# Two-layer encoder with feed-forward, pooling, differential and cross attention, and gating

A Trainium2 kernel in Tile, and a series of changes to it. Each change is traced through the code, then its result is given.

The kernel runs six stages, a feed-forward, a mixing and a second feed-forward stage for each of two layers, on 256 rows held as two chunks of 128 partitions. Weights stream through `raw` by DMA; ScalarE and VectorE split each unit into a high and a low part (`wh`, `wl`), and TensorE adds three products per pair in PSUM banks tagged `acc`, `ma` and `mb`. The mixing stage builds pooled, differential-attention and cross-attention branches in `yh` and `yl`, gates them with twelve sigmoid tiles and projects the result. Data order comes from tracked tile accesses; slots come from pools in which the tiles of one tag are first written in code order. `issue_after` adds edges without data; many of them make transposes or PV matmuls wait for a chosen matmul that stands later in the code, so that TensorE stays filled.

## The inputs

The reference program's inputs, by name, type and shape:

~~~text
x: float32 [1, 256, 1024]
mem: float32 [1, 256, 1024]
positions: int32 [1, 256]
ffn1_pre_g: float32 [2, 1024]
ffn1_w_up: float32 [2, 1024, 5632]
ffn1_w_down: float32 [2, 2816, 1024]
ffn1_post_g: float32 [2, 1024]
mix_pre_g: float32 [2, 1024]
w_in: float32 [2, 1024, 2048]
pool_w: float32 [2, 4, 64, 64]
pool_scale: float32 [2, 256]
da_lambda_q1: float32 [2, 64]
da_lambda_k1: float32 [2, 64]
da_lambda_q2: float32 [2, 64]
da_lambda_k2: float32 [2, 64]
da_subln_g: float32 [2, 128]
mem_norm_g: float32 [2, 1024]
w_mem_kv: float32 [2, 1024, 512]
w_gate: float32 [2, 1024, 3072]
b_gate: float32 [2, 3072]
w_br_pool: float32 [2, 256, 1024]
w_br_da: float32 [2, 512, 1024]
w_br_ca: float32 [2, 256, 1024]
w_out: float32 [2, 1024, 1024]
mix_post_g: float32 [2, 1024]
ffn2_pre_g: float32 [2, 1024]
ffn2_w_up: float32 [2, 1024, 5632]
ffn2_w_down: float32 [2, 2816, 1024]
ffn2_post_g: float32 [2, 1024]
~~~

## The kernel

This version passes the check below.

~~~python
import math
from contextlib import ExitStack
import concourse.bass as bass
import concourse.tile as tile
from concourse import mybir
from concourse.masks import make_identity
from concourse._compat import with_exitstack
F32 = mybir.dt.float32
F32R = mybir.dt.float32r
BF16 = mybir.dt.bfloat16
I32 = mybir.dt.int32
AF = mybir.ActivationFunctionType
ALU = mybir.AluOpType
AX = mybir.AxisListType
P = 128
D = 1024
KT = D // P
S = 256
DEPTH = 2
D_FF = 2816
NUP = D_FF // P
NPR = NUP // 2
EPS = 1e-6
MAGIC = 12582912.0
TURN = 6.283185
HEADS = 4
QSCALE = 64 ** -0.5
NGATE = 12
WARM = 28
FINE = 6
T_DOWN = 26
T_UP = 37
T_HID = 12
T_HID_A = 20
T_ROPE = 16
T_DA = (306, 350, 432, 466)
T_PV = (322, 368, 446, 484)
T_LN = (406, 515)
T_CA = (556, 618)
T_CAV = (562, 624)
N_CST = 2 * S + 16 + 80
@with_exitstack
def encoder_kernel(ctx, tc, x_d, mem_d, pos_d, w_d, gains_d, cols_d, lamv_d, poolw_d, cst_d, out_d):
    nc = tc.nc
    PSUM = bass.MemoryType.PSUM
    const = ctx.enter_context(tc.tile_pool(name="const", bufs=1))
    rawp = ctx.enter_context(tc.tile_pool(name="rawp", bufs=3))
    wts = ctx.enter_context(tc.tile_pool(name="wts", bufs=5))
    xts = ctx.enter_context(tc.tile_pool(name="xts", bufs=2))
    hids = ctx.enter_context(tc.tile_pool(name="hids", bufs=12))
    mixp = ctx.enter_context(tc.tile_pool(name="mixp", bufs=1))
    s4 = ctx.enter_context(tc.tile_pool(name="s4", bufs=2))
    s2 = ctx.enter_context(tc.tile_pool(name="s2", bufs=5))
    gbp = ctx.enter_context(tc.tile_pool(name="gbp", bufs=2))
    small = ctx.enter_context(tc.tile_pool(name="small", bufs=8))
    accp = ctx.enter_context(tc.tile_pool(name="accp", bufs=4, space=PSUM))
    mmp = ctx.enter_context(tc.tile_pool(name="mmp", bufs=2, space=PSUM))
    def acc_bank():
        return accp.tile([P, 512], F32, name="acc")
    def ma_bank():
        return mmp.tile([P, 512], F32, name="ma")
    def mb_bank():
        return mmp.tile([P, 512], F32, name="mb")
    def t2(shape=(P, 512), dt=F32):
        return s2.tile(list(shape), dt, name="s2")
    def sm(n):
        return small.tile([P, n], F32, name="sm")
    x = [const.tile([P, D], F32, name=f"x{c}") for c in range(2)]
    def load_x(c):
        for b in range(2):
            fs = slice(b * 512, (b + 1) * 512)
            nc.sync.dma_start(out=x[c][:, fs], in_=x_d[c * P:(c + 1) * P, fs])
    def gain(row):
        g = gbp.tile([P, D], F32, name="gain")
        nc.sync.dma_start(out=g, in_=gains_d[row].partition_broadcast(P))
        return g
    nxt = [0]
    raws = []
    fine = [0]
    def load_unit(parts=1):
        raw = rawp.tile([P, 2048], F32, name="raw")
        n = 2048 // parts
        for i in range(parts):
            nc.sync.dma_start(out=raw[:, i * n:(i + 1) * n], in_=w_d[nxt[0]][:, i * n:(i + 1) * n])
        nxt[0] += 1
        raws.append(raw)
    def next_unit():
        parts = 4 if fine[0] > 0 else 2
        fine[0] -= 1
        if not raws:
            load_unit()
        raw = raws.pop(0)
        h = wts.tile([P, 2048], F32R, name="wh")
        l = wts.tile([P, 2048], F32R, name="wl")
        n = 2048 // parts
        for s in range(parts):
            cs = slice(s * n, (s + 1) * n)
            nc.scalar.copy(out=h[:, cs], in_=raw[:, cs])
            nc.vector.tensor_tensor(out=l[:, cs], in0=raw[:, cs], in1=h.bitcast(F32)[:, cs], op=ALU.subtract)
        return h, l
    mhalf = const.tile([P, 4], F32, name="mhalf")
    nc.gpsimd.memset(mhalf, -0.5)
    ident = const.tile([P, P], F32, name="ident")
    make_identity(nc, ident)
    def issue_after(late, early):
        for i in late:
            tc.add_manual_dep(i.ins, early.ins.name, mybir.DependencyInfo(mybir.DependencyClass.NoSync, mybir.DependencyReason.DATA),
                              reason="issue order")
    def rsqrt(v, n):
        r = sm(n)
        nc.gpsimd.tensor_tensor(out=r, in0=v, in1=mhalf[:, :n], op=ALU.pow)
        return r
    def rstd_of(halves, fold=1.0, between=None):
        s = sm(2)
        for i, h in enumerate(halves):
            junk = small.tile([P, 512], BF16, name="junk", bufs=2)
            nc.scalar.activation(out=junk, in_=h, func=AF.Square, scale=fold / 32.0, accum_out=s[:, i:i + 1])
        v = sm(1)
        var = nc.vector.tensor_scalar(out=v, in0=s[:, 0:1], scalar1=s[:, 1:2], scalar2=fold * fold * EPS, op0=ALU.add, op1=ALU.add)
        if between:
            between(var)
        return rsqrt(v, 1)
    def split(ps, h, l):
        nc.scalar.copy(out=h, in_=ps)
        nc.vector.tensor_tensor(out=l, in0=ps, in1=h.bitcast(F32), op=ALU.subtract)
    def halves(t):
        return [t[:, 0:512], t[:, 512:1024]]
    def xt_pair():
        return xts.tile([P, 2, KT, P], F32R, name="xh"), xts.tile([P, 2, KT, P], F32R, name="xl")
    def pre_norm(c, src, g, xh, xl):
        xn = s4.tile([P, D], F32, name="s4")
        def gained(var):
            for b in range(2):
                fs = slice(b * 512, (b + 1) * 512)
                issue_after([nc.vector.tensor_tensor(out=xn[:, fs], in0=src[b], in1=g[:, fs], op=ALU.mult)], var)
        r = rstd_of(src, 1.0, gained)
        for b in range(2):
            fs = slice(b * 512, (b + 1) * 512)
            nc.vector.tensor_scalar(out=xn[:, fs], in0=xn[:, fs], scalar1=r, scalar2=None, op0=ALU.mult)
        def turn():
            tps = []
            for b in range(2):
                ps = mb_bank()
                for k in range(4):
                    i = 4 * b + k
                    tps.append(nc.tensor.transpose(out=ps[:, k * P:(k + 1) * P], in_=xn[:, i * P:(i + 1) * P], identity=ident))
                pv = ps.rearrange("p (k t) -> p k t", t=P)
                split(pv, xh[:, c, b * 4:b * 4 + 4, :], xl[:, c, b * 4:b * 4 + 4, :])
            return tps
        return turn
    def post_norm(c, banks, g, half_step):
        ts = [t2(), t2()]
        def gained(var):
            for b in range(2):
                nc.vector.tensor_tensor(out=ts[b], in0=banks[b], in1=g[:, b * 512:(b + 1) * 512], op=ALU.mult)
        r = rstd_of(banks, 2.0 if half_step else 1.0, gained)
        for b in range(2):
            fs = slice(b * 512, (b + 1) * 512)
            nc.vector.scalar_tensor_tensor(out=x[c][:, fs], in0=ts[b], scalar=r, in1=x[c][:, fs], op0=ALU.mult, op1=ALU.add)
    def mm3(out, pairs):
        n = 3 * len(pairs)
        done = []
        i = 0
        for (ah, al), (bh, bl) in pairs:
            for lhsT, rhs in ((ah, bh), (ah, bl), (al, bh)):
                done.append(nc.tensor.matmul(out=out, lhsT=lhsT, rhs=rhs, start=(i == 0), stop=(i == n - 1)))
                i += 1
        return done
    def kview(w):
        return w[0].rearrange("p (k m) -> p k m", k=KT), w[1].rearrange("p (k m) -> p k m", k=KT)
    def form_a(out, w, ms, xx):
        wh, wl = kview(w)
        return mm3(out, [((wh[:, k, ms], wl[:, k, ms]), (xx[0][:, :, k, :], xx[1][:, :, k, :])) for k in range(KT)])
    def form_b(out, w, c, xx):
        wh, wl = kview(w)
        return mm3(out, [((xx[0][:, c, k, :], xx[1][:, c, k, :]), (wh[:, k, :], wl[:, k, :])) for k in range(KT)])
    def form_b2(out, lo, hi, c, xx):
        pairs = []
        for i, w in enumerate((lo, hi)):
            wh, wl = (t.rearrange("p (k m) -> p k m", k=4) for t in w)
            pairs += [((xx[0][:, c, 4 * i + k, :], xx[1][:, c, 4 * i + k, :]), (wh[:, k, :], wl[:, k, :])) for k in range(4)]
        return mm3(out, pairs)
    def rows_chunk(c, banks, todo, lhs_of, first, last):
        done = []
        for b in range(2):
            fs = slice(b * 512, (b + 1) * 512)
            for (w, kk) in todo:
                wh = w[0].rearrange("p (k m) -> p k m", k=2)
                wl = w[1].rearrange("p (k m) -> p k m", k=2)
                for k in range(2):
                    ah, al = lhs_of(c, kk, k)
                    for i, (a, ww) in enumerate(((ah, wh), (ah, wl), (al, wh))):
                        done.append(nc.tensor.matmul(
                            out=banks[b], lhsT=a, rhs=ww[:, k, fs],
                            start=(kk == first and k == 0 and i == 0),
                            stop=(kk == last and k == 1 and i == 2),
                        ))
        return done
    def tail(banks, todo, lhs_of, first, last, g_post, half_step, finish):
        for c in range(2):
            done = rows_chunk(c, banks[c], todo, lhs_of, first, last)
            if c == 1 and tps:
                issue_after(tps, done[T_DOWN])
            post_norm(c, banks[c], g_post, half_step)
            tps = finish(c)
        return tps
    def ffn(xx, late, g_post, finish, ahead):
        fine[0] = FINE
        hid = {}
        acc = [[None, None], [None, None]]
        def hid_pair(p):
            hid[p] = (hids.tile([P, 2, 2, P], F32R, name="hid"), hids.tile([P, 2, 2, P], F32R, name="hid"))
            return hid[p]
        def lhs_of(c, kk, k):
            return hid[kk][0][:, c, k, :], hid[kk][1][:, c, k, :]
        def down(p):
            w = next_unit()
            if p == 0:
                for c in range(2):
                    acc[c] = [acc_bank(), acc_bank()]
            for c in range(2):
                rows_chunk(c, acc[c], [(w, p)], lhs_of, 0, NPR - 1)
        ws = [next_unit() for _ in range(4)]
        for p in range(2):
            hid_pair(p)
        done, wait = [], []
        order = [(0, 0), (0, 1), (1, 0), (1, 1)] if late else [(0, 0), (1, 0), (0, 1), (1, 1)]
        for c, p in order:
            ps = ma_bank()
            now = form_b2(ps, ws[2 * p], ws[2 * p + 1], c, xx)
            done += now
            if c == 0 and p == 1 and late:
                issue_after(late, done[T_UP])
            issue_after(wait, now[T_HID])
            wait = []
            sg = t2((P, 2, P))
            nc.scalar.activation(out=sg, in_=ps[:, 0:256].rearrange("p (u m) -> p u m", u=2), func=AF.Silu)
            hn = t2((P, 2, P))
            nc.vector.tensor_tensor(out=hn, in0=ps[:, 256:512].rearrange("p (u m) -> p u m", u=2), in1=sg, op=ALU.mult)
            tp = mb_bank()
            for u in range(2):
                wait.append(nc.tensor.transpose(out=tp[:, u * P:(u + 1) * P], in_=hn[:, u, :], identity=ident))
            tv = tp[:, 0:256].rearrange("p (u t) -> p u t", u=2)
            split(tv, hid[p][0][:, c], hid[p][1][:, c])
        for p in range(2, NPR):
            hh, hl = hid_pair(p)
            pa = ma_bank()
            pb = mb_bank()
            for u in range(2):
                w = next_unit()
                us = slice(u * S, (u + 1) * S)
                now = form_a(pa[:, us], w, slice(0, P), xx)
                now += form_a(pb[:, us], w, slice(P, 2 * P), xx)
                issue_after(wait, now[T_HID_A])
                wait = []
            sg = t2()
            nc.scalar.activation(out=sg, in_=pa, func=AF.Silu)
            hn = t2()
            nc.vector.tensor_tensor(out=hn, in0=pb, in1=sg, op=ALU.mult)
            hv = hn.rearrange("p (u c t) -> p c u t", u=2, c=2)
            split(hv, hh, hl)
            if p - 2 <= NPR - 4:
                down(p - 2)
            if p == 4:
                turns = ahead()
            if p == 6:
                for t in turns:
                    t()
        todo = [(next_unit(), p) for p in range(NPR - 3, NPR)]
        return tail(acc, todo, lhs_of, 0, NPR - 1, g_post, True, finish)
    cst = const.tile([P, N_CST], F32, name="cst")
    colt = const.tile([P, DEPTH * 27], F32, name="colt")
    lamt = const.tile([P, DEPTH * 2], F32, name="lamt")
    lams = const.tile([P, DEPTH * 2], F32, name="lams")
    lamc = const.tile([P, DEPTH], F32, name="lamc")
    gsub = const.tile([P, DEPTH], F32, name="gsub")
    csd = const.tile([P, 2, 16], F32, name="csd")
    snd = const.tile([P, 2, 16], F32, name="snd")
    lam_init = [0.8 - 0.6 * math.exp(-0.3 * l) for l in range(DEPTH)]
    def setup():
        nc.sync.dma_start(out=cst, in_=cst_d)
        nc.sync.dma_start(out=colt, in_=cols_d)
        lv = t2((P, DEPTH, 2, 2, 64))
        nc.sync.dma_start(out=lv.rearrange("p l i j d -> p (l i j d)"), in_=lamv_d.partition_broadcast(P))
        pos_i = const.tile([P, 2], I32, name="pos_i")
        nc.sync.dma_start(out=pos_i, in_=pos_d)
        prod = t2((P, DEPTH, 2, 64))
        nc.vector.tensor_tensor(out=prod, in0=lv[:, :, :, 0, :], in1=lv[:, :, :, 1, :], op=ALU.mult)
        nc.vector.reduce_sum(out=lams, in_=prod.rearrange("p l i d -> p (l i) d"), axis=AX.X)
        pf = sm(2)
        nc.vector.tensor_copy(out=pf, in_=pos_i)
        inv = cst[:, 2 * S:2 * S + 16].rearrange("p (c f) -> p c f", c=2)
        rc = cst[:, 2 * S + 16:2 * S + 96].rearrange("p (j n) -> p j n", j=5)
        ang = t2((P, 2, 8))
        nc.vector.tensor_tensor(out=ang, in0=inv, in1=pf.unsqueeze(2).broadcast_to([P, 2, 8]), op=ALU.mult)
        angf = ang.rearrange("p c f -> p (c f)")
        pieces = t2((P, 3, 16))
        pb = const.tile([P, 2, 16], BF16, name="pb")
        for i in range(2):
            nc.vector.tensor_copy(out=pb[:, i, :], in_=angf)
            nc.vector.tensor_copy(out=pieces[:, i, :], in_=pb[:, i, :])
            nc.vector.tensor_tensor(out=angf, in0=angf, in1=pieces[:, i, :], op=ALU.subtract)
        nc.vector.tensor_copy(out=pieces[:, 2, :], in_=angf)
        pr = t2((P, 3, 5, 16))
        for i in range(3):
            nc.vector.tensor_tensor(out=pr[:, i], in0=rc, in1=pieces[:, i, :].unsqueeze(1).broadcast_to([P, 5, 16]), op=ALU.mult)
        prf = pr.rearrange("p i j n -> p (i j n)")
        tmp = t2((P, 240))
        def fract(t, tm):
            nc.vector.tensor_scalar(out=tm, in0=t, scalar1=MAGIC, scalar2=None, op0=ALU.add)
            nc.vector.tensor_scalar(out=tm, in0=tm, scalar1=-MAGIC, scalar2=None, op0=ALU.add)
            nc.vector.tensor_tensor(out=t, in0=t, in1=tm, op=ALU.subtract)
        fract(prf, tmp)
        turns = const.tile([P, 32], F32, name="turns")
        nc.vector.reduce_sum(out=turns[:, 0:16], in_=pr.rearrange("p i j n -> p n (i j)"), axis=AX.X)
        fract(turns[:, 0:16], tmp[:, 0:16])
        nc.vector.tensor_scalar(out=turns[:, 16:32], in0=turns[:, 0:16], scalar1=0.25, scalar2=None, op0=ALU.add)
        fract(turns[:, 16:32], tmp[:, 16:32])
        tv = turns.rearrange("p (z c f) -> p z c f", z=2, c=2)
        nc.scalar.activation(out=snd[:, :, 8:16], in_=tv[:, 0], func=AF.Sin, scale=TURN)
        nc.scalar.activation(out=snd[:, :, 0:8], in_=tv[:, 0], func=AF.Sin, scale=-TURN)
        nc.scalar.activation(out=csd[:, :, 0:8], in_=tv[:, 1], func=AF.Sin, scale=TURN)
        nc.vector.tensor_copy(out=csd[:, :, 8:16], in_=csd[:, :, 0:8])
    def preload(func, after):
        t = sm(1)
        i = nc.scalar.activation(out=t, in_=mhalf[:, 0:1], func=func)
        if after is not None:
            issue_after([i], after)
        return i
    def softmax_exp(banks, z):
        mx = sm(4)
        for m, b in enumerate(banks):
            nc.vector.reduce_max(out=mx[:, 2 * m:2 * m + 2], in_=b.rearrange("p (h k) -> p h k", h=2), axis=AX.X)
        nm = sm(4)
        nc.vector.tensor_scalar(out=nm, in0=mx, scalar1=-QSCALE, scalar2=None, op0=ALU.mult)
        es = []
        for m, b in enumerate(banks):
            e = t2((P, 2, S))
            for hh in range(2):
                i = 2 * m + hh
                last_exp[0] = nc.scalar.activation(out=e[:, hh, :], in_=b[:, hh * S:(hh + 1) * S], func=AF.Exp,
                                                   scale=QSCALE, bias=nm[:, i:i + 1], accum_out=z[:, i:i + 1])
            es.append(e)
        return es
    last_exp = [None]
    def lambdas():
        nc.scalar.activation(out=lamt, in_=lams, func=AF.Exp)
        for l in range(DEPTH):
            nc.vector.tensor_scalar(out=lamc[:, l:l + 1], in0=lamt[:, 2 * l:2 * l + 1], scalar1=lamt[:, 2 * l + 1:2 * l + 2],
                                    scalar2=lam_init[l], op0=ALU.subtract, op1=ALU.add)
            nc.vector.tensor_scalar(out=gsub[:, l:l + 1], in0=colt[:, l * 27 + 26:l * 27 + 27], scalar1=1.0 - lam_init[l], scalar2=None, op0=ALU.mult)
        nc.vector.tensor_scalar(out=lamc, in0=lamc, scalar1=-1.0, scalar2=None, op0=ALU.mult)
    def transposed(a, ins):
        tp = mb_bank()
        for hh in range(2):
            for kt in range(2):
                i = hh * 2 + kt
                ins.append(nc.tensor.transpose(out=tp[:, i * P:(i + 1) * P], in_=a[:, hh, kt * P:(kt + 1) * P], identity=ident))
        at = t2((P, 2, 2, P))
        nc.scalar.copy(out=at.rearrange("p h k q -> p (h k q)"), in_=tp)
        return at
    def mem_norm(l):
        g = gain(l * 7 + 3)
        mm = xt_pair()
        turns = []
        for c in range(2):
            m = []
            for b in range(2):
                t = hids.tile([P, 512], F32, name="hid")
                nc.sync.dma_start(out=t, in_=mem_d[c * P:(c + 1) * P, b * 512:(b + 1) * 512])
                m.append(t)
            turns.append(pre_norm(c, m, g, *mm))
        return mm, turns
    def mix(l, xx, late, g_post, mm, finish):
        fine[0] = FINE
        if l == 0:
            lambdas()
        colb = l * 27
        qkT = wts.tile([P, 2, 2, HEADS, P], F32, name="wh")
        qT, kT = qkT[:, 0], qkT[:, 1]
        kv = wts.tile([P, 2048], F32, name="wl")
        v = kv[:, 0:1024].rearrange("p (c m) -> p c m", c=2)
        qc = kv[:, 1024:1536].rearrange("p (t s) -> p t s", t=2)
        kc = kv[:, 1536:2048].rearrange("p (t s) -> p t s", t=2)
        vc = mixp.tile([P, 2, S], F32, name="vc")
        up = mixp.tile([P, 2, S + 16], F32, name="up")
        pooled = mixp.tile([P, 2, S], F32, name="pooled")
        pw = mixp.tile([P, 2, P], F32, name="pw")
        nc.sync.dma_start(out=pw, in_=poolw_d[l])
        ws = [next_unit() for _ in range(4)]
        done, wait = [], []
        for c in range(2):
            qk = s4.tile([P, D], F32, name="s4")
            for p in range(2):
                ps = ma_bank()
                now = form_b2(ps, ws[2 * p], ws[2 * p + 1], c, xx)
                done += now
                if c == 0 and p == 1:
                    issue_after(late, done[T_UP])
                issue_after(wait, now[T_ROPE])
                wait = []
                nc.scalar.copy(out=qk[:, p * 512:(p + 1) * 512], in_=ps)
            g = qk.rearrange("p (g d) -> p g d", d=64)
            a = t2((P, 16, 16))
            b = t2((P, 16, 16))
            nc.vector.tensor_tensor(out=a, in0=g[:, :, 0:16], in1=csd[:, c, :].unsqueeze(1).broadcast_to([P, 16, 16]), op=ALU.mult)
            nc.vector.tensor_tensor(out=b[:, :, 0:8], in0=g[:, :, 8:16], in1=snd[:, c, 0:8].unsqueeze(1).broadcast_to([P, 16, 8]), op=ALU.mult)
            nc.vector.tensor_tensor(out=b[:, :, 8:16], in0=g[:, :, 0:8], in1=snd[:, c, 8:16].unsqueeze(1).broadcast_to([P, 16, 8]), op=ALU.mult)
            nc.vector.tensor_tensor(out=g[:, :, 0:16], in0=a, in1=b, op=ALU.add)
            for dst, off in ((qT, 0), (kT, 512)):
                tp = mb_bank()
                for h in range(HEADS):
                    wait.append(nc.tensor.transpose(out=tp[:, h * P:(h + 1) * P], in_=qk[:, off + h * P:off + (h + 1) * P], identity=ident))
                nc.scalar.copy(out=dst[:, c], in_=tp.rearrange("p (h t) -> p h t", h=HEADS))
        ws = [next_unit() for _ in range(2)]
        fill, placed = [], []
        def place(at):
            placed.append((at, []))
            return placed[-1][1]
        for c in range(2):
            ps = ma_bank()
            now = form_b2(ps, ws[0], ws[1], c, xx)
            fill += now
            issue_after(wait, now[T_ROPE])
            wait = []
            nc.scalar.copy(out=v[:, c, :], in_=ps)
        w = next_unit()
        ps = ma_bank()
        for t in range(2):
            fill += form_a(ps[:, t * S:(t + 1) * S], w, slice(t * P, (t + 1) * P), xx)
        nc.vector.memset(up[:, :, 0:8], 0.0)
        nc.vector.memset(up[:, :, S + 8:S + 16], 0.0)
        nc.scalar.copy(out=up[:, :, 8:S + 8], in_=ps.rearrange("p (t s) -> p t s", t=2))
        w = next_unit()
        ps = ma_bank()
        for t in range(2):
            fill += form_a(ps[:, t * S:(t + 1) * S], w, slice(t * P, (t + 1) * P), xx)
        nc.scalar.copy(out=qc.rearrange("p t s -> p (t s)"), in_=ps)
        w = next_unit()
        ps = ma_bank()
        for t in range(2):
            fill += form_a(ps[:, t * S:(t + 1) * S], w, slice(t * P, (t + 1) * P), mm)
        nc.scalar.copy(out=kc.rearrange("p t s -> p (t s)"), in_=ps)
        w = next_unit()
        ps = ma_bank()
        for c in range(2):
            fill += form_b(ps[:, c * 256:(c + 1) * 256], w, c, mm)
        nc.scalar.copy(out=vc.rearrange("p c m -> p (c m)"), in_=ps)
        yh, yl = xt_pair()
        for c in range(2):
            cs = slice(c * P, (c + 1) * P)
            ob = acc_bank()
            for hp in range(2):
                banks = [acc_bank(), acc_bank()]
                for hh in range(2):
                    for m in range(2):
                        rs = slice(64 * m, 64 * m + 64)
                        nc.tensor.matmul(out=banks[m][:, hh * S:(hh + 1) * S], lhsT=qT[rs, c, 2 * hp + hh, :], rhs=kT[rs, :, 2 * hp + hh, :],
                                         start=True, stop=True)
                z = sm(4)
                e0, e1 = softmax_exp(banks, z)
                r = sm(4)
                nc.vector.reciprocal(out=r, in_=z)
                nr = sm(2)
                nc.vector.tensor_scalar(out=nr, in0=r[:, 2:4], scalar1=lamc[:, l:l + 1], scalar2=None, op0=ALU.mult)
                for hh in range(2):
                    nc.vector.tensor_scalar(out=e0[:, hh, :], in0=e0[:, hh, :], scalar1=r[:, hh:hh + 1], scalar2=None, op0=ALU.mult)
                    nc.vector.scalar_tensor_tensor(out=e0[:, hh, :], in0=e1[:, hh, :], scalar=nr[:, hh:hh + 1], in1=e0[:, hh, :],
                                                   op0=ALU.mult, op1=ALU.add)
                at = transposed(e0, place(T_DA[2 * c + hp]))
                pv = place(T_PV[2 * c + hp])
                for hh in range(2):
                    h = 2 * hp + hh
                    for kt in range(2):
                        pv.append(nc.tensor.matmul(out=ob[:, h * P:(h + 1) * P], lhsT=at[:, hh, kt, :], rhs=v[:, kt, h * P:(h + 1) * P],
                                                   start=(kt == 0), stop=(kt == 1)))
            ss = sm(4)
            for h in range(HEADS):
                junk = small.tile([P, 512], BF16, name="junk", bufs=2)
                nc.scalar.activation(out=junk[:, 0:P], in_=ob[:, h * P:(h + 1) * P], func=AF.Square, scale=P ** -0.5, accum_out=ss[:, h:h + 1])
            vv = sm(4)
            nc.vector.tensor_scalar(out=vv, in0=ss, scalar1=EPS, scalar2=None, op0=ALU.add)
            r = rsqrt(vv, 4)
            on = t2((P, HEADS, P))
            nc.vector.tensor_tensor(out=on, in0=ob.rearrange("p (h e) -> p h e", h=HEADS), in1=r.unsqueeze(2).broadcast_to([P, HEADS, P]), op=ALU.mult)
            tp = mb_bank()
            ln = place(T_LN[c])
            for h in range(HEADS):
                ln.append(nc.tensor.transpose(out=tp[:, h * P:(h + 1) * P], in_=on[:, h, :], identity=ident))
            tv = tp.rearrange("p (h q) -> p h q", h=HEADS)
            nc.scalar.activation(out=yh[:, c, 2:6, :], in_=tv, func=AF.Copy, scale=gsub[:, l:l + 1])
            nc.vector.scalar_tensor_tensor(out=yl[:, c, 2:6, :], in0=tv, scalar=gsub[:, l:l + 1], in1=yh.bitcast(F32)[:, c, 2:6, :],
                                           op0=ALU.mult, op1=ALU.subtract)
        for c in range(2):
            cs = slice(c * P, (c + 1) * P)
            banks = [acc_bank(), acc_bank()]
            for t in range(2):
                for m in range(2):
                    rs = slice(64 * m, 64 * m + 64)
                    nc.tensor.matmul(out=banks[m][:, t * S:(t + 1) * S], lhsT=qc[rs, t, cs], rhs=kc[rs, t, :], start=True, stop=True)
            z = sm(4)
            es = softmax_exp(banks, z)
            r = sm(4)
            nc.vector.reciprocal(out=r, in_=z)
            yb = acc_bank()
            for m in range(2):
                for t in range(2):
                    i = 2 * m + t
                    nc.vector.tensor_scalar(out=es[m][:, t, :], in0=es[m][:, t, :], scalar1=r[:, i:i + 1], scalar2=None, op0=ALU.mult)
                pt = transposed(es[m], place(T_CA[c]))
                pv = place(T_CAV[c])
                for t in range(2):
                    hs = slice((2 * t + m) * 64, (2 * t + m) * 64 + 64)
                    for kt in range(2):
                        pv.append(nc.tensor.matmul(out=yb[64 * m:64 * m + 64, t * P:(t + 1) * P], lhsT=vc[:, kt, hs], rhs=pt[:, t, kt, :],
                                                   start=(kt == 0), stop=(kt == 1)))
            split(yb[:, 0:256].rearrange("p (t q) -> p t q", t=2), yh[:, c, 6:8, :], yl[:, c, 6:8, :])
        rcnt = cst[:, 0:2 * S].rearrange("p (t s) -> p t s", t=2)
        W = S + 16
        pa = s4.tile([P, 2, W], F32, name="s4")
        pb = s4.tile([P, 2, W], F32, name="s4")
        nc.vector.tensor_tensor(out=pa[:, :, 1:W], in0=up[:, :, 0:W - 1], in1=up[:, :, 1:W], op=ALU.add)
        lo, hi = slice(0, 64), slice(64, 128)
        cen = slice(8, 8 + S)
        nc.vector.tensor_tensor(out=pooled[lo, 0, :], in0=pa[lo, 0, cen], in1=rcnt[lo, 0, :], op=ALU.mult)
        nc.vector.tensor_tensor(out=pb[:, :, 2:W - 1], in0=pa[:, :, 1:W - 2], in1=pa[:, :, 3:W], op=ALU.add)
        nc.vector.tensor_tensor(out=pooled[hi, 0, :], in0=pb[hi, 0, cen], in1=rcnt[hi, 0, :], op=ALU.mult)
        nc.vector.tensor_tensor(out=pa[:, 1, 4:W - 3], in0=pb[:, 1, 2:W - 5], in1=pb[:, 1, 6:W - 1], op=ALU.add)
        nc.vector.tensor_tensor(out=pooled[lo, 1, :], in0=pa[lo, 1, cen], in1=rcnt[lo, 1, :], op=ALU.mult)
        nc.vector.tensor_tensor(out=pb[hi, 1, 8:W - 7], in0=pa[hi, 1, 4:W - 11], in1=pa[hi, 1, 12:W - 3], op=ALU.add)
        nc.vector.tensor_tensor(out=pooled[hi, 1, :], in0=pb[hi, 1, cen], in1=rcnt[hi, 1, :], op=ALU.mult)
        nc.vector.tensor_tensor(out=pooled, in0=pooled, in1=up[:, :, cen], op=ALU.subtract)
        ps = mb_bank()
        for t in range(2):
            nc.tensor.matmul(out=ps[:, t * S:(t + 1) * S], lhsT=pw[:, t, :], rhs=pooled[:, t, :], start=True, stop=True)
        for t in range(2):
            sc = colt[:, colb + 24 + t:colb + 25 + t]
            pv = ps[:, t * S:(t + 1) * S].rearrange("p (c s) -> p c s", c=2)
            nc.scalar.activation(out=yh[:, :, t, :], in_=pv, func=AF.Copy, scale=sc)
            nc.vector.scalar_tensor_tensor(out=yl[:, :, t, :], in0=pv, scalar=sc, in1=yh.bitcast(F32)[:, :, t, :],
                                           op0=ALU.mult, op1=ALU.subtract)
        gates = []
        for i in range(NGATE):
            w = next_unit()
            ps = ma_bank()
            for f in range(2):
                fill += form_a(ps[:, f * S:(f + 1) * S], w, slice(f * P, (f + 1) * P), xx)
            gt = hids.tile([P, 512], F32, name="hid")
            br, ft = i // 4, 2 * (i % 4)
            for f in range(2):
                cb = colb + br * 8 + ft + f
                nc.scalar.activation(out=gt[:, f * S:(f + 1) * S], in_=ps[:, f * S:(f + 1) * S], func=AF.Identity, bias=colt[:, cb:cb + 1])
            gates.append(gt)
        for at, ins in placed:
            issue_after(ins, fill[at])
        for gt in gates:
            sg = nc.scalar.activation(out=gt, in_=gt, func=AF.Sigmoid)
            issue_after([sg], last_exp[0])
        preload(AF.Silu, sg)
        mg = xt_pair()
        kts = [(0, 2), (2, 6), (6, 8)]
        for u in range(4):
            w = next_unit()
            wh, wl = kview(w)
            banks = [ma_bank(), mb_bank(), acc_bank()]
            for i, (k0, k1) in enumerate(kts):
                for f in range(2):
                    ms = slice(f * P, (f + 1) * P)
                    mm3(banks[i][:, f * S:(f + 1) * S],
                        [((wh[:, k, ms], wl[:, k, ms]), (yh[:, :, k, :], yl[:, :, k, :])) for k in range(k0, k1)])
            ts = []
            for i in range(3):
                gt = gates[i * 4 + u]
                nc.vector.tensor_tensor(out=gt, in0=banks[i], in1=gt, op=ALU.mult)
                ts.append(gt)
            nc.gpsimd.tensor_tensor(out=ts[0], in0=ts[0], in1=ts[1], op=ALU.add)
            nc.vector.tensor_tensor(out=ts[0], in0=ts[0], in1=ts[2], op=ALU.add)
            split(ts[0].rearrange("p (f c s) -> p c f s", f=2, c=2), mg[0][:, :, 2 * u:2 * u + 2, :], mg[1][:, :, 2 * u:2 * u + 2, :])
        def lhs_of(c, kk, k):
            return mg[0][:, c, 2 * kk + k, :], mg[1][:, c, 2 * kk + k, :]
        banks = [[acc_bank(), acc_bank()] for _ in range(2)]
        w = next_unit()
        for c in range(2):
            rows_chunk(c, banks[c], [(w, 0)], lhs_of, 0, 3)
        todo = [(next_unit(), i) for i in range(1, 4)]
        return tail(banks, todo, lhs_of, 0, 3, g_post, False, finish)
    stages = []
    for l in range(DEPTH):
        stages += [("ffn", l, 0), ("mix", l, 2), ("ffn", l, 5)]
    preload(AF.Silu, None)
    cur = xt_pair()
    load_x(0)
    g0 = gain(0)
    load_unit(2)
    load_x(1)
    load_unit()
    load_unit()
    warm = s2.tile([P, 512], BF16, name="s2")
    nc.vector.memset(warm, 0.0)
    wb = mb_bank()
    for _ in range(WARM):
        nc.tensor.matmul(out=wb, lhsT=warm[:, 0:P], rhs=warm, start=True, stop=True)
    for c in range(2):
        pre_norm(c, halves(x[c]), g0, *cur)()
    late = []
    for i, (kind, l, row) in enumerate(stages):
        nx = {}
        def finish(c):
            if i + 1 == len(stages):
                for b in range(2):
                    fs = slice(b * 512, (b + 1) * 512)
                    nc.sync.dma_start(out=out_d[c * P:(c + 1) * P, fs], in_=x[c][:, fs])
                return []
            if c == 0:
                nx["xx"] = xt_pair()
                nx["g"] = gain(stages[i + 1][1] * 7 + stages[i + 1][2])
            return pre_norm(c, halves(x[c]), nx["g"], *nx["xx"])()
        if kind == "ffn":
            def ahead():
                if i == 0:
                    setup()
                if row == 0:
                    nx["mem"], turns = mem_norm(l)
                    return turns
                return []
            late = ffn(cur, late, gain(l * 7 + row + 1), finish, ahead)
        else:
            late = mix(l, cur, late, gain(l * 7 + 4), mem, finish)
        cur, mem = nx.get("xx"), nx.get("mem")
def _constants(np):
    c = np.zeros((P, N_CST), np.float32)
    pos = np.arange(S)
    for gi, w in enumerate((2, 4, 8, 16)):
        cnt = np.clip(pos + w // 2, 0, S) - np.clip(pos - w // 2, 0, S)
        rows = slice(64 * (gi % 2), 64 * (gi % 2) + 64)
        cols = slice((gi // 2) * S, (gi // 2 + 1) * S)
        c[rows, cols] = (1.0 / cnt).astype(np.float32)
    inv = np.float32(500000.0) ** (-np.arange(0, 16, 2, dtype=np.float32) / np.float32(16))
    c[:, 2 * S:2 * S + 16] = np.tile(inv.astype(np.float32), 2)
    num = 0x28BE60DB9391054A7F09D5F47D4D377
    bits = 124
    rest = num
    for j in range(5):
        top = rest.bit_length()
        sh = max(top - 12, 0)
        piece = rest >> sh
        c[:, 2 * S + 16 + 16 * j:2 * S + 32 + 16 * j] = np.float32(math.ldexp(piece, sh - bits))
        rest -= piece << sh
    return c
def _pack(a, np):
    L = DEPTH
    units = []
    def cols(w, idx):
        units.append(np.ascontiguousarray(w[:, idx].reshape(KT, P, 256).transpose(1, 0, 2)).reshape(P, 2048))
    def wide(w, idx):
        both = w[:, idx].reshape(2, 4, P, 512).transpose(0, 2, 1, 3)
        units.extend(np.ascontiguousarray(both[i]).reshape(P, 2048) for i in range(2))
    def rows(w, j):
        units.append(np.ascontiguousarray(w[256 * j:256 * (j + 1)].reshape(2, P, D).transpose(1, 0, 2)).reshape(P, 2048))
    def ffn(up, down):
        def u(i):
            cols(up, np.r_[P * i:P * i + P, D_FF + P * i:D_FF + P * i + P])
        for p in range(2):
            idx = np.r_[256 * p:256 * p + 256, D_FF + 256 * p:D_FF + 256 * p + 256]
            wide(up, idx)
        for p in range(2, NPR):
            u(2 * p)
            u(2 * p + 1)
            if p - 2 <= NPR - 4:
                rows(down, p - 2)
        for p in range(NPR - 3, NPR):
            rows(down, p)
    for l in range(L):
        ffn(a["ffn1_w_up"][l], a["ffn1_w_down"][l])
        wi = a["w_in"][l]
        for s in (256, 768, 1280):
            wide(wi, slice(s, s + 512))
        for s in (0, 1792):
            cols(wi, slice(s, s + 256))
        for s in (0, 256):
            cols(a["w_mem_kv"][l], slice(s, s + 256))
        for i in range(NGATE):
            cols(a["w_gate"][l], slice(256 * i, 256 * i + 256))
        br = np.concatenate([a["w_br_pool"][l], a["w_br_da"][l], a["w_br_ca"][l]], axis=0)
        for i in range(4):
            cols(br, slice(256 * i, 256 * i + 256))
        for j in range(4):
            rows(a["w_out"][l], j)
        ffn(a["ffn2_w_up"][l], a["ffn2_w_down"][l])
    return np.stack(units)
def kernel(**inputs):
    import numpy as np
    import concourse.bacc as bacc
    from concourse.bass_utils import run_bass_kernel_spmd
    a = {k: np.asarray(v) for k, v in inputs.items()}
    L = DEPTH
    gains = np.stack([a[n][l] for l in range(L) for n in
                      ("ffn1_pre_g", "ffn1_post_g", "mix_pre_g", "mem_norm_g", "mix_post_g", "ffn2_pre_g", "ffn2_post_g")])
    cols = []
    for l in range(L):
        cols += [a["b_gate"][l].reshape(24, P), a["pool_scale"][l].reshape(2, P), a["da_subln_g"][l].reshape(1, P)]
    cols = np.ascontiguousarray(np.concatenate(cols, axis=0).T)
    lamv = np.concatenate([a[n][l] for l in range(L) for n in ("da_lambda_q1", "da_lambda_k1", "da_lambda_q2", "da_lambda_k2")])
    poolw = np.zeros((L, P, 2, P), np.float32)
    for g in range(4):
        r = slice(64 * (g % 2), 64 * (g % 2) + 64)
        poolw[:, r, g // 2, r] = a["pool_w"][:, g]
    arrays = {
        "x": np.ascontiguousarray(a["x"][0]),
        "mem": np.ascontiguousarray(a["mem"][0]),
        "pos": np.ascontiguousarray(a["positions"].reshape(2, P).T),
        "w": _pack(a, np),
        "gains": gains,
        "cols": cols,
        "lamv": lamv,
        "poolw": poolw,
        "cst": _constants(np),
    }
    nc = bacc.Bacc("TRN2", target_bir_lowering=False, num_devices=1)
    args = [nc.dram_tensor(f"in_{n}", v.shape, mybir.dt.from_np(v.dtype), kind="ExternalInput").ap() for n, v in arrays.items()]
    out = nc.dram_tensor("out", (S, D), F32, kind="ExternalOutput").ap()
    with tile.TileContext(nc) as tc:
        encoder_kernel(tc, *args, out)
    r = run_bass_kernel_spmd(nc, [{f"in_{n}": v for n, v in arrays.items()}], core_ids=[0])
    return np.asarray(r.results[0]["out"]).reshape(1, S, D)
~~~

## The check

Each version is built for the chip and then run in the instruction-level simulator with its race detector on. The run must end, and the outputs must be finite and agree with the reference within bounds. A version can fail by a data race (a PSUM bank conflict among them), a semaphore race, a deadlock, NaN or inf, wrong values, a read of memory that it has not written, or a refusal by the build. The simulator fills memory that was never written with NaN and refuses most reads of bytes that still belong to an earlier tile. Tile gives a tile its slot at its first write; tiles of one tag take their slots in the order in which the code first writes them, while other ready work may be reordered; a deadlock over slots is found when the kernel is built.

## Change 1, to the kernel above

~~~diff
--- before.py
+++ after.py
@@ -544,15 +544,13 @@
             w = next_unit()
             ps = ma_bank()
             for f in range(2):
-                fill += form_a(ps[:, f * S:(f + 1) * S], w, slice(f * P, (f + 1) * P), xx)
+                form_a(ps[:, f * S:(f + 1) * S], w, slice(f * P, (f + 1) * P), xx)
             gt = hids.tile([P, 512], F32, name="hid")
             br, ft = i // 4, 2 * (i % 4)
             for f in range(2):
                 cb = colb + br * 8 + ft + f
                 nc.scalar.activation(out=gt[:, f * S:(f + 1) * S], in_=ps[:, f * S:(f + 1) * S], func=AF.Identity, bias=colt[:, cb:cb + 1])
             gates.append(gt)
-        for at, ins in placed:
-            issue_after(ins, fill[at])
         for gt in gates:
             sg = nc.scalar.activation(out=gt, in_=gt, func=AF.Sigmoid)
             issue_after([sg], last_exp[0])
~~~

The change stops collecting the gate matmuls in `fill` and deletes the loop that tied the attention transposes and matmuls in `placed` to positions in that list. Two things are to be checked: whether tracked dependencies alone order the attention transposes and PV matmuls after the data they read, and whether the `acc`, `mb`, `s2` and `hid` tiles can all get slots in code order without those edges.

`issue_after` adds only `NoSync` edges, which fix an issue order. The data stays named in the operands: `transposed` reads `e0` after the `scalar_tensor_tensor` that writes it, and each differential-attention PV matmul reads `at`, copied from `tp`, and `v`, copied from `ps`. Tile accesses are tracked and semaphores follow from them, so each read stays behind its write.

The deleted edges made earlier code wait for later code. Per `c`, the first writes on `acc` are two score banks, then `ob`, then the two score banks of `hp = 1`; each pair of score banks ends in `softmax_exp`, so three of four slots need to be live at once. Cross-attention takes two banks and `yb`, again three. Each `tp` on `mb` is emptied by the code right after it, within two slots. `s2` holds `e0`, `e1` and `at`, three of five. `hid` holds twelve gates in twelve slots, after the feed-forward and memory tiles have had their last readers.

Ahead of `tail`, the transposes still tied inside `mix` wait on matmuls into `ma`, which attention never takes; those tied in `tail` wait on matmuls into `acc` banks that already have their slots. First writes per tag keep code order, so the earliest unissued instruction that waits on no later matmul finds its slot.

Verdict: it passes the check.

Result: the version passed the check.

## Change 2, on top of change 1

~~~diff
--- before.py
+++ after.py
@@ -29,15 +29,9 @@
 WARM = 28
 FINE = 6
 T_DOWN = 26
-T_UP = 37
+T_UP = 30
 T_HID = 12
-T_HID_A = 20
 T_ROPE = 16
-T_DA = (306, 350, 432, 466)
-T_PV = (322, 368, 446, 484)
-T_LN = (406, 515)
-T_CA = (556, 618)
-T_CAV = (562, 624)
 N_CST = 2 * S + 16 + 80
 @with_exitstack
 def encoder_kernel(ctx, tc, x_d, mem_d, pos_d, w_d, gains_d, cols_d, lamv_d, poolw_d, cst_d, out_d):
@@ -251,7 +245,7 @@
                 us = slice(u * S, (u + 1) * S)
                 now = form_a(pa[:, us], w, slice(0, P), xx)
                 now += form_a(pb[:, us], w, slice(P, 2 * P), xx)
-                issue_after(wait, now[T_HID_A])
+                issue_after(wait, now[2 * T_HID])
                 wait = []
             sg = t2()
             nc.scalar.activation(out=sg, in_=pa, func=AF.Silu)
@@ -350,12 +344,12 @@
                                     scalar2=lam_init[l], op0=ALU.subtract, op1=ALU.add)
             nc.vector.tensor_scalar(out=gsub[:, l:l + 1], in0=colt[:, l * 27 + 26:l * 27 + 27], scalar1=1.0 - lam_init[l], scalar2=None, op0=ALU.mult)
         nc.vector.tensor_scalar(out=lamc, in0=lamc, scalar1=-1.0, scalar2=None, op0=ALU.mult)
-    def transposed(a, ins):
+    def transposed(a):
         tp = mb_bank()
         for hh in range(2):
             for kt in range(2):
                 i = hh * 2 + kt
-                ins.append(nc.tensor.transpose(out=tp[:, i * P:(i + 1) * P], in_=a[:, hh, kt * P:(kt + 1) * P], identity=ident))
+                nc.tensor.transpose(out=tp[:, i * P:(i + 1) * P], in_=a[:, hh, kt * P:(kt + 1) * P], identity=ident)
         at = t2((P, 2, 2, P))
         nc.scalar.copy(out=at.rearrange("p h k q -> p (h k q)"), in_=tp)
         return at
@@ -413,38 +407,33 @@
                     wait.append(nc.tensor.transpose(out=tp[:, h * P:(h + 1) * P], in_=qk[:, off + h * P:off + (h + 1) * P], identity=ident))
                 nc.scalar.copy(out=dst[:, c], in_=tp.rearrange("p (h t) -> p h t", h=HEADS))
         ws = [next_unit() for _ in range(2)]
-        fill, placed = [], []
-        def place(at):
-            placed.append((at, []))
-            return placed[-1][1]
         for c in range(2):
             ps = ma_bank()
             now = form_b2(ps, ws[0], ws[1], c, xx)
-            fill += now
             issue_after(wait, now[T_ROPE])
             wait = []
             nc.scalar.copy(out=v[:, c, :], in_=ps)
         w = next_unit()
         ps = ma_bank()
         for t in range(2):
-            fill += form_a(ps[:, t * S:(t + 1) * S], w, slice(t * P, (t + 1) * P), xx)
+            form_a(ps[:, t * S:(t + 1) * S], w, slice(t * P, (t + 1) * P), xx)
         nc.vector.memset(up[:, :, 0:8], 0.0)
         nc.vector.memset(up[:, :, S + 8:S + 16], 0.0)
         nc.scalar.copy(out=up[:, :, 8:S + 8], in_=ps.rearrange("p (t s) -> p t s", t=2))
         w = next_unit()
         ps = ma_bank()
         for t in range(2):
-            fill += form_a(ps[:, t * S:(t + 1) * S], w, slice(t * P, (t + 1) * P), xx)
+            form_a(ps[:, t * S:(t + 1) * S], w, slice(t * P, (t + 1) * P), xx)
         nc.scalar.copy(out=qc.rearrange("p t s -> p (t s)"), in_=ps)
         w = next_unit()
         ps = ma_bank()
         for t in range(2):
-            fill += form_a(ps[:, t * S:(t + 1) * S], w, slice(t * P, (t + 1) * P), mm)
+            form_a(ps[:, t * S:(t + 1) * S], w, slice(t * P, (t + 1) * P), mm)
         nc.scalar.copy(out=kc.rearrange("p t s -> p (t s)"), in_=ps)
         w = next_unit()
         ps = ma_bank()
         for c in range(2):
-            fill += form_b(ps[:, c * 256:(c + 1) * 256], w, c, mm)
+            form_b(ps[:, c * 256:(c + 1) * 256], w, c, mm)
         nc.scalar.copy(out=vc.rearrange("p c m -> p (c m)"), in_=ps)
         yh, yl = xt_pair()
         for c in range(2):
@@ -467,13 +456,12 @@
                     nc.vector.tensor_scalar(out=e0[:, hh, :], in0=e0[:, hh, :], scalar1=r[:, hh:hh + 1], scalar2=None, op0=ALU.mult)
                     nc.vector.scalar_tensor_tensor(out=e0[:, hh, :], in0=e1[:, hh, :], scalar=nr[:, hh:hh + 1], in1=e0[:, hh, :],
                                                    op0=ALU.mult, op1=ALU.add)
-                at = transposed(e0, place(T_DA[2 * c + hp]))
-                pv = place(T_PV[2 * c + hp])
+                at = transposed(e0)
                 for hh in range(2):
                     h = 2 * hp + hh
                     for kt in range(2):
-                        pv.append(nc.tensor.matmul(out=ob[:, h * P:(h + 1) * P], lhsT=at[:, hh, kt, :], rhs=v[:, kt, h * P:(h + 1) * P],
-                                                   start=(kt == 0), stop=(kt == 1)))
+                        nc.tensor.matmul(out=ob[:, h * P:(h + 1) * P], lhsT=at[:, hh, kt, :], rhs=v[:, kt, h * P:(h + 1) * P],
+                                         start=(kt == 0), stop=(kt == 1))
             ss = sm(4)
             for h in range(HEADS):
                 junk = small.tile([P, 512], BF16, name="junk", bufs=2)
@@ -484,9 +472,8 @@
             on = t2((P, HEADS, P))
             nc.vector.tensor_tensor(out=on, in0=ob.rearrange("p (h e) -> p h e", h=HEADS), in1=r.unsqueeze(2).broadcast_to([P, HEADS, P]), op=ALU.mult)
             tp = mb_bank()
-            ln = place(T_LN[c])
             for h in range(HEADS):
-                ln.append(nc.tensor.transpose(out=tp[:, h * P:(h + 1) * P], in_=on[:, h, :], identity=ident))
+                nc.tensor.transpose(out=tp[:, h * P:(h + 1) * P], in_=on[:, h, :], identity=ident)
             tv = tp.rearrange("p (h q) -> p h q", h=HEADS)
             nc.scalar.activation(out=yh[:, c, 2:6, :], in_=tv, func=AF.Copy, scale=gsub[:, l:l + 1])
             nc.vector.scalar_tensor_tensor(out=yl[:, c, 2:6, :], in0=tv, scalar=gsub[:, l:l + 1], in1=yh.bitcast(F32)[:, c, 2:6, :],
@@ -507,13 +494,12 @@
                 for t in range(2):
                     i = 2 * m + t
                     nc.vector.tensor_scalar(out=es[m][:, t, :], in0=es[m][:, t, :], scalar1=r[:, i:i + 1], scalar2=None, op0=ALU.mult)
-                pt = transposed(es[m], place(T_CA[c]))
-                pv = place(T_CAV[c])
+                pt = transposed(es[m])
                 for t in range(2):
                     hs = slice((2 * t + m) * 64, (2 * t + m) * 64 + 64)
                     for kt in range(2):
-                        pv.append(nc.tensor.matmul(out=yb[64 * m:64 * m + 64, t * P:(t + 1) * P], lhsT=vc[:, kt, hs], rhs=pt[:, t, kt, :],
-                                                   start=(kt == 0), stop=(kt == 1)))
+                        nc.tensor.matmul(out=yb[64 * m:64 * m + 64, t * P:(t + 1) * P], lhsT=vc[:, kt, hs], rhs=pt[:, t, kt, :],
+                                         start=(kt == 0), stop=(kt == 1))
             split(yb[:, 0:256].rearrange("p (t q) -> p t q", t=2), yh[:, c, 6:8, :], yl[:, c, 6:8, :])
         rcnt = cst[:, 0:2 * S].rearrange("p (t s) -> p t s", t=2)
         W = S + 16
~~~

The change deletes the `fill`/`place` bookkeeping, lowers `T_UP` to 30, and ties the `wait` transposes of the pair loop to `now[2 * T_HID]` instead of `now[T_HID_A]`. Two things are to be checked: whether the matmuls up to `done[T_UP]` need nothing that the `late` transposes write, and whether `now[2 * T_HID]` can issue before the `wait` transposes first write their `mb` tile.

`form_b2` returns 2 x 4 x 3 = 24 matmuls, so `done[30]` is the seventh one of pass `(0, 1)`. Of `xx`, matmuls 0 to 30 read only the `c = 0` half, and they write two `ma` banks. `late` holds the `c = 1` transposes, which write `mb`. This anchor holds.

In the first feed-forward stage, after pass `(1, 1)`, `wait` holds two transposes into that pass's `tp = mb_bank()`. At `p = 2`, `u = 0`, each `form_a` returns 3 x 8 = 24 matmuls: `now[0]` to `now[23]` write `pa`, and `now[24]` is the first write of `pb = mb_bank()`. The transposes must follow `now[24]`. On tag `mb`, `pb` comes after `tp`, so `now[24]` must follow the transposes. Two slots do not help, because the order closes the circle.

`hid[1]` never gets its `c = 1` half. Four units of `p = 2` and `p = 3` and the one of `down(1)` hold all five `wh` slots. The next unit stops at `nc.scalar.copy`, three `raw` slots stay full, and layer 0's `up` never frees its single slot.

Verdict: it deadlocks.

Result: the version deadlocked.

~~~text
DeadlockException: Deadlock detected!
Tile up_7665 (needed by I-7992, InstMemset from kernel.py::420) is waiting for a slot of tag 'up' (without tag= or offset=, a tile's tag is its name) of pool 'mixp' (bufs=1); all of that tag's slots are held by up_2070.
Tile wh_722 (needed by I-724, InstTensorCopy from kernel.py::92) is waiting for a slot of tag 'wh' (without tag= or offset=, a tile's tag is its name) of pool 'wts' (bufs=5); all of that tag's slots are held by wh_402, wh_462, wh_568, wh_624, wh_686.
Tile gain_1950 (needed by I-1951, InstDMACopy from kernel.py::69) is waiting for a slot of tag 'gain' (without tag= or offset=, a tile's tag is its name) of pool 'gbp' (bufs=2); all of that tag's slots are held by gain_212, gain_913.
[cut]
~~~

## Change 3, on top of change 1

~~~diff
--- before.py
+++ after.py
@@ -512,8 +512,8 @@
                 for t in range(2):
                     hs = slice((2 * t + m) * 64, (2 * t + m) * 64 + 64)
                     for kt in range(2):
-                        pv.append(nc.tensor.matmul(out=yb[64 * m:64 * m + 64, t * P:(t + 1) * P], lhsT=vc[:, kt, hs], rhs=pt[:, t, kt, :],
-                                                   start=(kt == 0), stop=(kt == 1)))
+                        nc.tensor.matmul(out=yb[64 * m:64 * m + 64, t * P:(t + 1) * P], lhsT=vc[:, kt, hs], rhs=pt[:, t, kt, :],
+                                         start=(kt == 0), stop=(kt == 1))
             split(yb[:, 0:256].rearrange("p (t q) -> p t q", t=2), yh[:, c, 6:8, :], yl[:, c, 6:8, :])
         rcnt = cst[:, 0:2 * S].rearrange("p (t s) -> p t s", t=2)
         W = S + 16
@@ -585,7 +585,6 @@
     stages = []
     for l in range(DEPTH):
         stages += [("ffn", l, 0), ("mix", l, 2), ("ffn", l, 5)]
-    preload(AF.Silu, None)
     cur = xt_pair()
     load_x(0)
     g0 = gain(0)
~~~

The change issues the cross-attention PV matmuls without appending them to `pv`, and removes the `preload(AF.Silu, None)` call before the first stage. Two things are to be checked: whether no remaining code needs the matmuls in the list made by `place(T_CAV[c])`, and whether every later activation gets its table and its inputs without the early `preload`.

`place(T_CAV[c])` still returns a list, which now stays empty. In the version it starts from, no line outside `place` reads `placed`, so no line needs the matmuls in its lists. The matmuls are still issued by `nc.tensor.matmul` with the same `start` and `stop`. They read `vc` and `pt` and write `yb[64 * m:64 * m + 64, ...]`, and `split(yb[:, 0:256]...` reads `yb`; all three tiles are tracked through the operands, whether or not Python keeps the returned handle. The pooling code assigns its own `pv` before using it.

`preload(AF.Silu, None)` runs one activation from `mhalf` into `t = sm(1)`. Nothing reads `t`, and this call drops the returned instruction. `mhalf` keeps its `memset` for `rsqrt` and for `preload(AF.Silu, sg)`. The Trainium skill, on its page "ScalarE: Activation LUTs", states that the compiler back end puts a table load before every activation that needs one, so the first `AF.Silu` in `ffn` brings its own table. Tag `sm` has one tile fewer for its eight slots.

Verdict: it passes the check.

Result: the version passed the check.

## Change 4, to the kernel above

~~~diff
--- before.py
+++ after.py
@@ -434,12 +434,12 @@
         w = next_unit()
         ps = ma_bank()
         for t in range(2):
-            fill += form_a(ps[:, t * S:(t + 1) * S], w, slice(t * P, (t + 1) * P), xx)
+            form_a(ps[:, t * S:(t + 1) * S], w, slice(t * P, (t + 1) * P), xx)
         nc.scalar.copy(out=qc.rearrange("p t s -> p (t s)"), in_=ps)
         w = next_unit()
         ps = ma_bank()
         for t in range(2):
-            fill += form_a(ps[:, t * S:(t + 1) * S], w, slice(t * P, (t + 1) * P), mm)
+            form_a(ps[:, t * S:(t + 1) * S], w, slice(t * P, (t + 1) * P), mm)
         nc.scalar.copy(out=kc.rearrange("p t s -> p (t s)"), in_=ps)
         w = next_unit()
         ps = ma_bank()
~~~

The change stops adding the `qc` and `kc` projection matmuls to `fill`, so each later entry moves 96 places forward while the `T_` constants stay. Two things are to be checked: whether every index in `placed` still falls inside `fill`, and whether the gate matmuls up to each shifted anchor can issue without a slot or result from the attention work tied behind it.

Ahead of the gates `fill` now holds 48 matmuls for `v`, 48 for `up` and 48 for `vc`, 144 in all. Twelve gates of 2 x 24 bring it to 720. The smallest index, 306, is gate matmul 162, in gate 3; the largest, 624, is gate matmul 480, the first of gate 10. Every index is inside the list. `qc` and `kc` still reach the score matmuls through tracked tiles.

Gates 0 to 10 read `xx` and weights and write `ma`, while attention writes its PSUM tiles to `acc` and `mb`. Each `ma` bank is emptied by `AF.Identity` into a `gt`; twelve `gt` tiles fit twelve `hid` slots whose earlier tiles belong to the feed-forward stage before. The sigmoids behind `last_exp[0]` are therefore not needed for a slot.

While attention waits, `qkT` holds one of five `wh` slots and `kv` one of five `wl` slots. Four of each remain for gate units, freed by their own 48 matmuls, and the branch units come later on both tags. Each anchor issues without the work tied behind it.

Verdict: it passes the check.

Result: the version passed the check.

## Change 5, on top of change 3

~~~diff
--- before.py
+++ after.py
@@ -29,15 +29,9 @@
 WARM = 28
 FINE = 6
 T_DOWN = 26
-T_UP = 37
+T_UP = 30
 T_HID = 12
-T_HID_A = 20
 T_ROPE = 16
-T_DA = (306, 350, 432, 466)
-T_PV = (322, 368, 446, 484)
-T_LN = (406, 515)
-T_CA = (556, 618)
-T_CAV = (562, 624)
 N_CST = 2 * S + 16 + 80
 @with_exitstack
 def encoder_kernel(ctx, tc, x_d, mem_d, pos_d, w_d, gains_d, cols_d, lamv_d, poolw_d, cst_d, out_d):
@@ -224,7 +218,7 @@
         for p in range(2):
             hid_pair(p)
         done, wait = [], []
-        order = [(0, 0), (0, 1), (1, 0), (1, 1)] if late else [(0, 0), (1, 0), (0, 1), (1, 1)]
+        order = [(0, 0), (0, 1), (1, 0), (1, 1)]
         for c, p in order:
             ps = ma_bank()
             now = form_b2(ps, ws[2 * p], ws[2 * p + 1], c, xx)
@@ -251,7 +245,7 @@
                 us = slice(u * S, (u + 1) * S)
                 now = form_a(pa[:, us], w, slice(0, P), xx)
                 now += form_a(pb[:, us], w, slice(P, 2 * P), xx)
-                issue_after(wait, now[T_HID_A])
+                issue_after(wait, now[2 * T_HID])
                 wait = []
             sg = t2()
             nc.scalar.activation(out=sg, in_=pa, func=AF.Silu)
@@ -350,12 +344,12 @@
                                     scalar2=lam_init[l], op0=ALU.subtract, op1=ALU.add)
             nc.vector.tensor_scalar(out=gsub[:, l:l + 1], in0=colt[:, l * 27 + 26:l * 27 + 27], scalar1=1.0 - lam_init[l], scalar2=None, op0=ALU.mult)
         nc.vector.tensor_scalar(out=lamc, in0=lamc, scalar1=-1.0, scalar2=None, op0=ALU.mult)
-    def transposed(a, ins):
+    def transposed(a):
         tp = mb_bank()
         for hh in range(2):
             for kt in range(2):
                 i = hh * 2 + kt
-                ins.append(nc.tensor.transpose(out=tp[:, i * P:(i + 1) * P], in_=a[:, hh, kt * P:(kt + 1) * P], identity=ident))
+                nc.tensor.transpose(out=tp[:, i * P:(i + 1) * P], in_=a[:, hh, kt * P:(kt + 1) * P], identity=ident)
         at = t2((P, 2, 2, P))
         nc.scalar.copy(out=at.rearrange("p h k q -> p (h k q)"), in_=tp)
         return at
@@ -413,38 +407,33 @@
                     wait.append(nc.tensor.transpose(out=tp[:, h * P:(h + 1) * P], in_=qk[:, off + h * P:off + (h + 1) * P], identity=ident))
                 nc.scalar.copy(out=dst[:, c], in_=tp.rearrange("p (h t) -> p h t", h=HEADS))
         ws = [next_unit() for _ in range(2)]
-        fill, placed = [], []
-        def place(at):
-            placed.append((at, []))
-            return placed[-1][1]
         for c in range(2):
             ps = ma_bank()
             now = form_b2(ps, ws[0], ws[1], c, xx)
-            fill += now
             issue_after(wait, now[T_ROPE])
             wait = []
             nc.scalar.copy(out=v[:, c, :], in_=ps)
         w = next_unit()
         ps = ma_bank()
         for t in range(2):
-            fill += form_a(ps[:, t * S:(t + 1) * S], w, slice(t * P, (t + 1) * P), xx)
+            form_a(ps[:, t * S:(t + 1) * S], w, slice(t * P, (t + 1) * P), xx)
         nc.vector.memset(up[:, :, 0:8], 0.0)
         nc.vector.memset(up[:, :, S + 8:S + 16], 0.0)
         nc.scalar.copy(out=up[:, :, 8:S + 8], in_=ps.rearrange("p (t s) -> p t s", t=2))
         w = next_unit()
         ps = ma_bank()
         for t in range(2):
-            fill += form_a(ps[:, t * S:(t + 1) * S], w, slice(t * P, (t + 1) * P), xx)
+            form_a(ps[:, t * S:(t + 1) * S], w, slice(t * P, (t + 1) * P), xx)
         nc.scalar.copy(out=qc.rearrange("p t s -> p (t s)"), in_=ps)
         w = next_unit()
         ps = ma_bank()
         for t in range(2):
-            fill += form_a(ps[:, t * S:(t + 1) * S], w, slice(t * P, (t + 1) * P), mm)
+            form_a(ps[:, t * S:(t + 1) * S], w, slice(t * P, (t + 1) * P), mm)
         nc.scalar.copy(out=kc.rearrange("p t s -> p (t s)"), in_=ps)
         w = next_unit()
         ps = ma_bank()
         for c in range(2):
-            fill += form_b(ps[:, c * 256:(c + 1) * 256], w, c, mm)
+            form_b(ps[:, c * 256:(c + 1) * 256], w, c, mm)
         nc.scalar.copy(out=vc.rearrange("p c m -> p (c m)"), in_=ps)
         yh, yl = xt_pair()
         for c in range(2):
@@ -467,13 +456,12 @@
                     nc.vector.tensor_scalar(out=e0[:, hh, :], in0=e0[:, hh, :], scalar1=r[:, hh:hh + 1], scalar2=None, op0=ALU.mult)
                     nc.vector.scalar_tensor_tensor(out=e0[:, hh, :], in0=e1[:, hh, :], scalar=nr[:, hh:hh + 1], in1=e0[:, hh, :],
                                                    op0=ALU.mult, op1=ALU.add)
-                at = transposed(e0, place(T_DA[2 * c + hp]))
-                pv = place(T_PV[2 * c + hp])
+                at = transposed(e0)
                 for hh in range(2):
                     h = 2 * hp + hh
                     for kt in range(2):
-                        pv.append(nc.tensor.matmul(out=ob[:, h * P:(h + 1) * P], lhsT=at[:, hh, kt, :], rhs=v[:, kt, h * P:(h + 1) * P],
-                                                   start=(kt == 0), stop=(kt == 1)))
+                        nc.tensor.matmul(out=ob[:, h * P:(h + 1) * P], lhsT=at[:, hh, kt, :], rhs=v[:, kt, h * P:(h + 1) * P],
+                                         start=(kt == 0), stop=(kt == 1))
             ss = sm(4)
             for h in range(HEADS):
                 junk = small.tile([P, 512], BF16, name="junk", bufs=2)
@@ -484,9 +472,8 @@
             on = t2((P, HEADS, P))
             nc.vector.tensor_tensor(out=on, in0=ob.rearrange("p (h e) -> p h e", h=HEADS), in1=r.unsqueeze(2).broadcast_to([P, HEADS, P]), op=ALU.mult)
             tp = mb_bank()
-            ln = place(T_LN[c])
             for h in range(HEADS):
-                ln.append(nc.tensor.transpose(out=tp[:, h * P:(h + 1) * P], in_=on[:, h, :], identity=ident))
+                nc.tensor.transpose(out=tp[:, h * P:(h + 1) * P], in_=on[:, h, :], identity=ident)
             tv = tp.rearrange("p (h q) -> p h q", h=HEADS)
             nc.scalar.activation(out=yh[:, c, 2:6, :], in_=tv, func=AF.Copy, scale=gsub[:, l:l + 1])
             nc.vector.scalar_tensor_tensor(out=yl[:, c, 2:6, :], in0=tv, scalar=gsub[:, l:l + 1], in1=yh.bitcast(F32)[:, c, 2:6, :],
@@ -507,8 +494,7 @@
                 for t in range(2):
                     i = 2 * m + t
                     nc.vector.tensor_scalar(out=es[m][:, t, :], in0=es[m][:, t, :], scalar1=r[:, i:i + 1], scalar2=None, op0=ALU.mult)
-                pt = transposed(es[m], place(T_CA[c]))
-                pv = place(T_CAV[c])
+                pt = transposed(es[m])
                 for t in range(2):
                     hs = slice((2 * t + m) * 64, (2 * t + m) * 64 + 64)
                     for kt in range(2):
@@ -585,6 +571,7 @@
     stages = []
     for l in range(DEPTH):
         stages += [("ffn", l, 0), ("mix", l, 2), ("ffn", l, 5)]
+    preload(AF.Silu, None)
     cur = xt_pair()
     load_x(0)
     g0 = gain(0)
~~~

The change deletes the `fill`/`place` bookkeeping, restores the first `preload`, sets `T_UP` to 30, fixes one `order` in `ffn`, and ties the pair loop's `wait` transposes to `now[2 * T_HID]`. Two things are to be checked: whether `now[2 * T_HID]` can issue before those transposes first write their `mb` tile, and whether the fixed `order` suits a stage with empty `late`.

After the last pass of `order`, `(1, 1)`, `wait` holds two transposes that first write that pass's `tp = mb_bank()`. At `p = 2`, `u = 0`, `form_a` returns 3 x 8 = 24 matmuls per call, so `now[23]` is that iteration's last into `pa` on `ma` and `now[24]` the first into `pb = mb_bank()`. The edge puts the transposes after `now[24]`. Tag `mb` is first written in code order, `tp` before `pb`, so `now[24]` waits for the transposes. Neither can issue, even with both `mb` slots free.

The `c = 1` half of `hid[1]` is never written, so `down(1)` keeps its unit. With the two units of `p = 2` and the two of `p = 3`, whose `pb` tiles are stuck, all five `wh` slots are held. The first unit of `p = 4` stops at `nc.scalar.copy`, `raw` stays full at three, and layer 0's `up` keeps its only slot.

The fixed `order` is harmless with empty `late`: the `and late` test skips the edge, and all four units and both halves of `xx` are written earlier in the code.

Verdict: it deadlocks.

Result: the version deadlocked.

~~~text
DeadlockException: Deadlock detected!
Tile up_7665 (needed by I-7992, InstMemset from kernel.py::420) is waiting for a slot of tag 'up' (without tag= or offset=, a tile's tag is its name) of pool 'mixp' (bufs=1); all of that tag's slots are held by up_2070.
Tile gain_1950 (needed by I-1951, InstDMACopy from kernel.py::69) is waiting for a slot of tag 'gain' (without tag= or offset=, a tile's tag is its name) of pool 'gbp' (bufs=2); all of that tag's slots are held by gain_212, gain_913.
Tile wh_722 (needed by I-724, InstTensorCopy from kernel.py::92) is waiting for a slot of tag 'wh' (without tag= or offset=, a tile's tag is its name) of pool 'wts' (bufs=5); all of that tag's slots are held by wh_402, wh_462, wh_568, wh_624, wh_686.
[cut]
~~~
